# Attention block and gated recurrence block, each with a convolutional feed-forward

A Trainium2 kernel in Tile, and a series of changes to it. Each change is traced through the code, then its result is given.

The residual `x` stays in SBUF as 128 partitions by 16 feature blocks by 256 tokens in fp32. `Weights` streams weight units through five `ws` slots on the sync queue, ScalarE and VectorE split each one except those of `plan_raw` into a high and a low part, and TensorE runs three matmuls per split product into the three `mm` banks of PSUM. Most evacuation, the attention heads, the recurrence and the gated convolution are generators in `bg`; every fourth `bg.tick()` advances each of them once, in queue order, between the matmuls, and their own PSUM tiles use the five `bg` banks. The framework tracks reads and writes of each tile and adds the semaphore waits, a DMA's reader waiting for its full completion count. A tile takes its slot at its first write, once the readers of the slot's earlier tile are done.

## The inputs

The reference program's inputs, by name, type and shape:

~~~text
x: float32 [1, 256, 2048]
pre_mix_norm: float32 [1, 2048]
w_in: float32 [1, 2048, 5656]
lambda_q1: float32 [1, 64]
lambda_k1: float32 [1, 64]
lambda_q2: float32 [1, 64]
lambda_k2: float32 [1, 64]
diff_subln: float32 [1, 128]
cmp_pos_k: float32 [1, 32, 128]
cmp_pos_v: float32 [1, 32, 128]
cmp_k_w1: float32 [1, 4096, 256]
cmp_k_w2: float32 [1, 256, 128]
cmp_v_w1: float32 [1, 4096, 256]
cmp_v_w2: float32 [1, 256, 128]
rel_bias: float32 [32, 16]
w_out: float32 [1, 2048, 2048]
post_mix_norm: float32 [1, 2048]
pre_ffn_norm: float32 [1, 2048]
w_up: float32 [1, 2048, 11264]
conv_w: float32 [1, 3, 11264]
conv_b: float32 [1, 11264]
w_down: float32 [1, 5632, 2048]
post_ffn_norm: float32 [1, 2048]
hgrn_w_in_2: float32 [1, 2048, 10240]
hgrn_w_out_2: float32 [1, 2048, 2048]
hgrn_gnorm_2: float32 [1, 128]
hgrn_lower_bounds_2: float32 [2, 1, 2048]
sconv_w_in_2: float32 [0, 2048, 6144]
sconv_w_conv_2: float32 [0, 3, 2048]
sconv_w_out_2: float32 [0, 2048, 2048]
ffn_w_in_2: float32 [1, 2048, 11264]
ffn_w_conv_2: float32 [1, 3, 11264]
ffn_w_out_2: float32 [1, 5632, 2048]
norm_pre_mix_2: float32 [1, 2048]
norm_post_mix_2: float32 [1, 2048]
norm_pre_ffn_2: float32 [1, 2048]
norm_post_ffn_2: float32 [1, 2048]
~~~

## The kernel

This version passes the check below.

~~~python
import math
from collections import deque
from contextlib import ExitStack
import numpy as np
import concourse.bass as bass
import concourse.tile as tile
from concourse import mybir
from concourse._compat import with_exitstack
F32 = mybir.dt.float32
F32R = mybir.dt.float32r
I32 = mybir.dt.int32
AF = mybir.ActivationFunctionType
ALU = mybir.AluOpType
AX = mybir.AxisListType
P = 128
T = 256
D = 2048
KB = D // P
DFF = 5632
FB = DFF // P
EPS = 1e-6
NEG = -1e30
TINY = 1e-30
LAM_INIT = 0.8 - 0.6 * math.exp(-0.3 * 0)
NCMP = 15
UNIT = 1024
VW = [408, 384, 384, 384]
LEVELS = [1, 2, 4, 8, 16, 32, 64]
LOAD_AHEAD = 4
SPLIT_AHEAD = 2
TICK = 4
def view(t, off, dims):
    a = t if isinstance(t, bass.AP) else t[:]
    return bass.AP(tensor=a.tensor, offset=a.offset + off, ap=[list(a.ap[0])] + [list(d) for d in dims])
class Background:
    def __init__(self):
        self.tasks = deque()
        self.count = 0
    def add(self, gen):
        self.tasks.append(gen)
    def step(self):
        for _ in range(len(self.tasks)):
            g = self.tasks.popleft()
            try:
                next(g)
                self.tasks.append(g)
            except StopIteration:
                pass
    def tick(self):
        self.count += 1
        if self.count % TICK == 0:
            self.step()
    def flush(self):
        while self.tasks:
            self.step()
class Weights:
    def __init__(self, nc, units, ws, wh, wl):
        self.nc, self.units = nc, units
        self.ws, self.wh, self.wl = ws, wh, wl
        self.cur = self.loaded = self.done = 0
        self.raw, self.hi, self.lo = {}, {}, {}
    def load(self, i):
        ap, nkb, ncols, _ = self.units[i]
        t = self.ws.tile([P, UNIT], F32, name="ws")
        v = t[:, :nkb * ncols].rearrange("p (k c) -> p k c", k=nkb)
        dst = v if len(ap.shape) == 3 else v.rearrange("p (b k) c -> p b k c", b=2)
        self.nc.sync.dma_start(dst, ap)
        self.raw[i] = v
    def split(self, i):
        _, nkb, ncols, split = self.units[i]
        if not split:
            return
        n = nkb * ncols
        h = self.wh.tile([P, UNIT], F32R, name="wh")[:, :n].rearrange("p (k c) -> p k c", k=nkb)
        l = self.wl.tile([P, UNIT], F32R, name="wl")[:, :n].rearrange("p (k c) -> p k c", k=nkb)
        src = self.raw[i]
        self.nc.scalar.activation(h, src, AF.Copy)
        self.nc.vector.tensor_tensor(l, src, h, op=ALU.subtract)
        self.hi[i], self.lo[i] = h, l
    def ahead(self, i):
        while self.loaded < min(len(self.units), i + 1 + LOAD_AHEAD):
            self.load(self.loaded)
            self.loaded += 1
            if self.done < self.loaded - LOAD_AHEAD + SPLIT_AHEAD:
                self.split(self.done)
                self.done += 1
        while self.done < min(len(self.units), i + 1 + SPLIT_AHEAD):
            self.split(self.done)
            self.done += 1
    def take(self):
        i = self.cur
        self.cur += 1
        self.ahead(i)
        raw = self.raw.pop(i)
        if self.units[i][3]:
            return self.hi.pop(i), self.lo.pop(i)
        return raw, None
@with_exitstack
def two_blocks(ctx: ExitStack, tc: tile.TileContext, a: dict, out: bass.AP, dbg=None):
    nc = tc.nc
    bg = Background()
    const = ctx.enter_context(tc.tile_pool(name="const", bufs=1))
    small = ctx.enter_context(tc.tile_pool(name="small", bufs=4))
    ws_p = ctx.enter_context(tc.tile_pool(name="ws", bufs=5))
    wh_p = ctx.enter_context(tc.tile_pool(name="wh", bufs=3))
    wl_p = ctx.enter_context(tc.tile_pool(name="wl", bufs=3))
    act_p = ctx.enter_context(tc.tile_pool(name="acts", bufs=1))
    ps_mm = ctx.enter_context(tc.tile_pool(name="ps_mm", bufs=3, space=bass.MemoryType.PSUM))
    ps_bg = ctx.enter_context(tc.tile_pool(name="ps_bg", bufs=5, space=bass.MemoryType.PSUM))
    dram = ctx.enter_context(tc.tile_pool(name="dram", bufs=1, space=bass.MemoryType.DRAM))
    ctx.enter_context(tc.manual_schedule())
    def mm_ps():
        return ps_mm.tile([P, 512], F32, name="mm")
    def bg_ps():
        return ps_bg.tile([P, 512], F32, name="bg")
    units = []
    def plan_f(arr, idx, nkb=KB, step=8):
        for k in range(0, nkb, step):
            n = min(step, nkb - k)
            units.append((arr[idx, :, k:k + n, :], n, P, True))
    def plan_pair(arr):
        for k in range(0, KB, 4):
            units.append((arr[0:2, :, k:k + 4, :].rearrange("b p k c -> p b k c"), 8, P, True))
    def plan_raw(arr, b):
        for l in range(0, 32, 8):
            units.append((arr[b, :, l:l + 8, :], 8, P, False))
    def plan_v(arr, width):
        for k in range(0, KB, 2):
            units.append((arr[:, k:k + 2, :], 2, width, True))
    def plan_d(arr, idx):
        k = 0
        for n in (8, 8, 7, 7, 7, 7):
            units.append((arr[idx, :, k:k + n, :], n, P, True))
            k += n
    plan_pair(a["win_f"])
    for i in range(2, 8):
        plan_f(a["win_f"], i)
    plan_v(a["win_va"], VW[0])
    for w in (a["cw1k"], a["cw1v"]):
        for b in range(2):
            plan_raw(w, b)
    for i in range(8):
        if i in (1, 4, 5):
            plan_v(a["win_vb"][{1: 0, 4: 1, 5: 2}[i]], 384)
        for j in range(3):
            plan_f(a["win_f"], 8 + 3 * i + j)
    plan_pair(a["wout"])
    for i in range(2, KB):
        plan_f(a["wout"], i)
    def plan_ffn(up, down):
        plan_pair(up)
        for i in range(2, 2 * FB):
            plan_f(up, i)
        for i in range(KB):
            plan_d(down, i)
    plan_ffn(a["wup"], a["wdown"])
    plan_pair(a["hin"])
    plan_f(a["hin"], 2)
    plan_f(a["hin"], 3)
    for c in range(4):
        plan_v(a["hv"][c], 512)
        for i in range(4 * c, 4 * c + 4):
            if i > 0:
                for j in range(4):
                    plan_f(a["hin"], 4 * i + j)
    plan_pair(a["hout"])
    for i in range(2, KB):
        plan_f(a["hout"], i)
    plan_ffn(a["f2in"], a["f2out"])
    W = Weights(nc, units, ws_p, wh_p, wl_p)
    x = act_p.tile([P, KB, T], F32, name="x")
    def slot(s, name, dtype=F32R):
        return act_p.tile([P, KB, T], dtype, name=name, tag=s)
    W.load(0)
    W.loaded = 1
    for k in range(0, KB, 4):
        nc.scalar.dma_start(x[:, k:k + 4, :], a["xT"][:, k:k + 4, :])
    def load_const(name, shape, dtype=F32):
        t = const.tile(shape, dtype, name="c_" + name)
        nc.gpsimd.dma_start(t, a[name])
        return t
    gains = load_const("gains", [P, 8, KB])
    ident = load_const("ident", [P, P])
    convw = load_const("convw", [P, 2 * FB, 3])
    convb = load_const("convb", [P, 2 * FB])
    f2conv = load_const("f2conv", [P, 2 * FB, 3])
    ones = const.tile([P, P], F32, name="ones")
    nc.vector.memset(ones, 1.0)
    half = const.tile([P, 2], F32, name="half")
    nc.vector.memset(half, -0.5)
    G_PRE1, G_POST1, G_PREF1, G_POSTF1, G_PRE2, G_POST2, G_PREF2, G_POSTF2 = range(8)
    def mm3(ps, h, l, rh, rl, first, last):
        nc.tensor.matmul(ps, h, rh, start=first, stop=False)
        nc.tensor.matmul(ps, h, rl, start=False, stop=False)
        nc.tensor.matmul(ps, l, rh, start=False, stop=last)
    def block(src, nkb=KB, step=8):
        ps = mm_ps()[:, :T]
        k = 0
        sizes = [8, 8] if nkb == KB else [8, 8, 7, 7, 7, 7]
        for n in sizes:
            h, l = W.take()
            for j in range(n):
                mm3(ps, h[:, j, :], l[:, j, :], src[0][:, k, :], src[1][:, k, :], k == 0, k == nkb - 1)
                k += 1
                bg.tick()
        return ps
    def pair(src, before):
        pss = [mm_ps()[:, :T] for _ in range(2)]
        for k0 in range(0, KB, 4):
            h, l = W.take()
            for j in range(4):
                k = k0 + j
                before(k)
                for b, ps in enumerate(pss):
                    mm3(ps, h[:, 4 * b + j, :], l[:, 4 * b + j, :], src[0][:, k, :], src[1][:, k, :], k == 0, k == KB - 1)
                bg.tick()
        return pss
    def v_chunk(src, width):
        pss = [mm_ps() for _ in range(2)]
        for u in range(KB // 2):
            h, l = W.take()
            for j in range(2):
                k = 2 * u + j
                for t, ps in enumerate(pss):
                    xh = src[0][:, k, t * P:(t + 1) * P]
                    xl = src[1][:, k, t * P:(t + 1) * P]
                    o = ps[:, :width]
                    nc.tensor.matmul(o, xh, h[:, j, :], start=k == 0, stop=False)
                    nc.tensor.matmul(o, xh, l[:, j, :], start=False, stop=False)
                    nc.tensor.matmul(o, xl, h[:, j, :], start=False, stop=k == KB - 1)
                bg.tick()
                bg.tick()
                bg.tick()
        return pss
    def rsqrt_of(ps2, scale, name):
        ms = small.tile([P, 2], F32, name=name + "_ms")
        nc.vector.tensor_scalar(ms, ps2, scale, EPS, op0=ALU.mult, op1=ALU.add)
        r = small.tile([P, 2], F32, name=name + "_r")
        nc.gpsimd.tensor_tensor(r, ms, half, op=ALU.pow)
        return r
    def spread(r):
        dg = small.tile([P, 2, P], F32, name="dg", bufs=2)
        for t in range(2):
            nc.vector.tensor_scalar(dg[:, t, :], ident, r[:, t:t + 1], None, op0=ALU.mult)
        ps = bg_ps()[:, :T]
        nc.tensor.matmul(ps, ones, dg.rearrange("p a b -> p (a b)"), start=True, stop=True)
        return ps
    class Front:
        def __init__(self, g, h):
            self.g, self.h = g, h
            self.ps = bg_ps()
            self.sq = {}
            self.R = self.r = None
        def make(self, k):
            gk = gains[:, self.g, k:k + 1]
            nc.scalar.activation(self.h[0][:, k, :], x[:, k, :], AF.Copy, scale=gk)
            nc.vector.scalar_tensor_tensor(self.h[1][:, k, :], x[:, k, :], gk, self.h[0][:, k, :],
                                           op0=ALU.mult, op1=ALU.subtract)
            self.sq[k] = small.tile([P, T], F32, name="sq", bufs=3)
            nc.scalar.activation(self.sq[k], x[:, k, :], AF.Square)
        def stat(self, k):
            sq = self.sq.pop(k)
            for t in range(2):
                nc.tensor.matmul(self.ps[:, t:t + 1], sq[:, t * P:(t + 1) * P], ones[:, 0:1],
                                 start=k == 0 and t == 0, stop=k == KB - 1, skip_group_check=True)
        def finish(self):
            self.r = rsqrt_of(self.ps[:, 0:2], 1.0 / D, "front")
            ps = spread(self.r)
            self.R = fr_p.tile([P, T], F32, name="R")
            nc.scalar.activation(self.R, ps, AF.Copy)
    fr_p = ctx.enter_context(tc.tile_pool(name="fr", bufs=2))
    class Back:
        def __init__(self, g, yg):
            self.g, self.yg = g, yg
            self.acc = fr_p.tile([P, T], F32, name="acc", bufs=1)
        def evac(self, m, ps):
            nc.scalar.activation(self.yg[:, m, :], ps, AF.Copy, scale=gains[:, self.g, m:m + 1])
            sq = small.tile([P, T], F32, name="ysq", bufs=2)
            if m == 0:
                nc.scalar.activation(self.acc, ps, AF.Square)
                return
            nc.scalar.activation(sq, ps, AF.Square)
            if m < KB - 1:
                nc.vector.tensor_add(self.acc, self.acc, sq)
            else:
                self.last = sq
        def factor(self):
            ps = bg_ps()
            for t in range(2):
                for s in (self.acc, self.last):
                    nc.tensor.matmul(ps[:, t:t + 1], s[:, t * P:(t + 1) * P], ones[:, 0:1],
                                     start=s is self.acc, stop=s is self.last)
            return spread(rsqrt_of(ps[:, 0:2], 1.0 / D, "back"))
        def residual(self, R, k, n):
            y = self.yg[:, k:k + n, :]
            nc.vector.tensor_tensor(y, y, R[:, None, :].to_broadcast([P, n, T]), op=ALU.mult)
            nc.vector.tensor_add(x[:, k:k + n, :], x[:, k:k + n, :], y)
    GROUPS = {0: 1, 1: 1, 2: 2, 4: 4, 8: 4, 12: 4}
    def boundary(back, g, h):
        R = back.factor() if back else None
        fr = Front(g, h)
        made = [0]
        def upto(k):
            while made[0] <= min(k, KB - 1):
                m = made[0]
                if m in GROUPS and back:
                    back.residual(R, m, GROUPS[m])
                fr.make(m)
                made[0] += 1
        def before(k):
            upto(k + 2)
            if k >= 1:
                fr.stat(k - 1)
        pss = pair(h, before)
        fr.stat(KB - 1)
        fr.finish()
        return fr, pss
    def later(fn, *args, lag=1):
        def gen():
            for _ in range(lag):
                yield
            fn(*args)
        bg.add(gen())
    with ExitStack() as ph:
        ac = ph.enter_context(tc.tile_pool(name="ac", bufs=1))
        hhl = (slot("A", "hh"), slot("B", "hl"))
        mhl = (ac.tile([P, KB, T], F32R, name="mh"), ac.tile([P, KB, T], F32R, name="ml"))
        V = ac.tile([P, 2, sum(VW)], F32, name="V")
        kT = ac.tile([P, 2, 2, T], F32, name="kT")
        pos = ac.tile([P, 2, 32], F32, name="pos")
        nc.gpsimd.dma_start(pos, a["pos"])
        subln = ac.tile([P, 1], F32, name="subln")
        nc.gpsimd.dma_start(subln, a["subln"])
        lq = ac.tile([64, 4], F32, name="lq")
        nc.gpsimd.dma_start(lq, a["lq"])
        cmask = ac.tile([P, 2, 2, NCMP], F32, name="cmask")
        nc.gpsimd.dma_start(cmask, a["cmask"])
        kcc = ac.tile([P, 2 * NCMP], F32, name="kcc")
        vcc = ac.tile([NCMP, 2, P], F32, name="vcc")
        gate = ac.tile([P, 2, 24], F32, name="gate")
        lam = ac.tile([P, 1], F32, name="lam")
        g08 = ac.tile([P, 1], F32, name="g08")
        bias = ac.tile([P, 16, T], F32, name="bias")
        pcs = [ac.tile([P, 2, P], F32, name=f"pcs{i}") for i in range(2)]
        for t in pcs:
            nc.vector.memset(t, 0.0)
        cp = ExitStack()
        cm = cp.enter_context(tc.tile_pool(name="cm", bufs=1))
        kcs = cm.tile([P, 2, 2, T], F32, name="kcs")
        blkT = [cm.tile([P, 32, 2 * NCMP], F32, name=f"blkT{i}") for i in range(2)]
        cw2 = cm.tile([P, 2, 2, P], F32, name="cw2")
        nc.gpsimd.dma_start(cw2, a["cw2"])
        relx = cm.tile([33, 16], F32, name="relx")
        nc.vector.memset(relx[32:33, :], NEG)
        nc.gpsimd.dma_start(relx[0:32, :], a["relb"])
        onehot = cm.tile([33, 384], F32, name="onehot")
        nc.gpsimd.dma_start(onehot, a["onehot"])
        def setup_small():
            ps = bg_ps()
            nc.tensor.matmul(ps[:16, :384], relx, onehot, start=True, stop=True)
            row = cm.tile([16, 384], F32, name="row")
            nc.vector.tensor_copy(row, ps[:16, :384])
            scr = dram.tile([16, P, 384], F32, name="scr")
            nc.gpsimd.dma_start(scr, row[:, None, :].to_broadcast([16, P, 384]))
            s = scr[:]
            nc.gpsimd.dma_start(bias, bass.AP(tensor=s.tensor, offset=s.offset + 127,
                                              ap=[[383, P], [P * 384, 16], [1, T]]))
            prod = small.tile([64, 2], F32, name="lprod")
            nc.vector.tensor_mul(prod, lq[:, 0:2], lq[:, 2:4])
            ps2 = bg_ps()
            nc.tensor.matmul(ps2[:, 0:2], ones[:64, :], prod, start=True, stop=True)
            e = small.tile([P, 2], F32, name="lexp")
            nc.scalar.activation(e, ps2[:, 0:2], AF.Exp)
            nc.vector.tensor_tensor(lam, e[:, 0:1], e[:, 1:2], op=ALU.subtract)
            nc.vector.tensor_scalar(lam, lam, LAM_INIT, None, op0=ALU.add)
            nc.vector.tensor_scalar(g08, subln, 1.0 - LAM_INIT, None, op0=ALU.mult)
        later(setup_small, lag=2)
        fr, pss = boundary(None, G_PRE1, hhl)
        def evac(dst, ps, scale=1.0):
            nc.vector.scalar_tensor_tensor(dst, ps, scale, fr.R, op0=ALU.mult, op1=ALU.mult)
        def gather_blocks(i, g):
            src = kcs[:, i, g, :]
            nc.vector.tensor_tensor(
                blkT[i][:, :, g * NCMP:(g + 1) * NCMP],
                view(src, 0, [[1, 32], [16, NCMP]]),
                pos[:, i, :, None].to_broadcast([P, 32, NCMP]), op=ALU.add)
        def evac_cmp(i, g, ps):
            evac(kcs[:, i, g, :], ps)
            gather_blocks(i, g)
        evac_cmp(0, 0, pss[0])
        evac_cmp(0, 1, pss[1])
        for g in range(2):
            later(evac_cmp, 1, g, block(hhl))
        for s in range(2):
            for g in range(2):
                later(evac, kT[:, s, g, :], block(hhl))
        def evac_v(pss, c):
            o = sum(VW[:c])
            for t in range(2):
                nc.scalar.activation(V[:, t, o:o + VW[c]], pss[t][:, :VW[c]], AF.Copy,
                                     scale=fr.r[:, t:t + 1])
            if c == 0:
                nc.scalar.activation(gate, V[:, :, 0:24], AF.Exp, scale=-1.0)
                nc.vector.tensor_scalar(gate, gate, 1.0, None, op0=ALU.add)
                nc.vector.reciprocal(gate, gate)
        later(evac_v, v_chunk(hhl, VW[0]), 0)
        bg.flush()
        hT = []
        for i in range(2):
            hps = [mm_ps() for _ in range(2)] if i == 0 else [mm_ps(), bg_ps()]
            for b in range(2):
                l = 0
                for _ in range(4):
                    w, _n = W.take()
                    for j in range(8):
                        nc.tensor.matmul(hps[b][:, :2 * NCMP], w[:, j, :], blkT[i][:, l, :],
                                         start=l == 0, stop=l == 31)
                        l += 1
            h = cm.tile([P, 2, 2 * NCMP], F32, name=f"hT{i}")
            for b in range(2):
                nc.scalar.activation(h[:, b, :], hps[b][:, :2 * NCMP], AF.Gelu_apprx_tanh)
            hT.append(h)
        def finish_cmp():
            ps = bg_ps()
            for b in range(2):
                nc.tensor.matmul(ps[:, :2 * NCMP], cw2[:, 0, b, :], hT[0][:, b, :],
                                 start=b == 0, stop=b == 1)
            nc.vector.tensor_copy(kcc, ps[:, :2 * NCMP])
            for g in range(2):
                ps = bg_ps()
                for b in range(2):
                    nc.tensor.matmul(ps[:NCMP, :P], hT[1][:, b, g * NCMP:(g + 1) * NCMP],
                                     cw2[:, 1, b, :], start=b == 0, stop=b == 1)
                nc.vector.tensor_copy(vcc[:, g, :], ps[:NCMP, :P])
        finish_cmp()
        cp.close()
        hp = ExitStack()
        at = hp.enter_context(tc.tile_pool(name="at", bufs=2))
        q3 = hp.enter_context(tc.tile_pool(name="q3", bufs=3))
        VS = {0: 24, 1: 24 + 256 + 512}
        VD = [24 + 256 + P * i for i in range(4)] + [24 + 256 + 512 + 256 + P * i for i in range(4)]
        def softmax_stats(n):
            return (small.tile([P, n], F32, name="mx"), small.tile([P, n], F32, name="ng"),
                    small.tile([P, n], F32, name="sm"), small.tile([P, n], F32, name="rc"))
        def score_max(dst, ps, b, mx):
            nc.vector.tensor_tensor_reduce(dst, ps, b, scale=1.0, scalar=NEG * 2, op0=ALU.add,
                                           op1=ALU.max, accum_out=mx)
        def inverse(rc, sm):
            nc.vector.tensor_scalar(rc, sm, TINY, None, op0=ALU.max)
            nc.vector.reciprocal(rc, rc)
        def split_out(kb, src, ps_like, gain=None):
            hi, lo = mhl[0][:, kb, :], mhl[1][:, kb, :]
            if gain is None:
                nc.scalar.activation(hi, src, AF.Copy)
                nc.vector.tensor_tensor(lo, src, hi, op=ALU.subtract)
            else:
                nc.scalar.activation(hi, src, AF.Copy, scale=gain)
                nc.vector.scalar_tensor_tensor(lo, src, gain, hi, op0=ALU.mult, op1=ALU.subtract)
        def nsa_head(i, q):
            g = i // 4
            bh = bias[:, 8 + i, :]
            psA, psB = bg_ps(), bg_ps()
            for s in range(2):
                nc.tensor.matmul(psA[:, s * T:(s + 1) * T], q[:, P:], kT[:, s, g, :], start=True, stop=True)
                nc.tensor.matmul(psB[:, s * P:(s + 1) * P], q[:, :P], kT[:, s, g, :P], start=True, stop=True)
            for t in range(2):
                nc.tensor.matmul(psB[:, T + 16 * t:T + 16 * t + NCMP], q[:, t * P:(t + 1) * P],
                                 kcc[:, g * NCMP:(g + 1) * NCMP], start=True, stop=True)
            yield
            mx, ng, sm, rc = softmax_stats(6)
            s_ = at.tile([P, 2, 384], F32, name="s_", bufs=3)
            c_ = at.tile([P, 2, NCMP], F32, name="ncs")
            for t in range(2):
                score_max(c_[:, t, :], psB[:, T + 16 * t:T + 16 * t + NCMP], cmask[:, 0, t, :], mx[:, t:t + 1])
            for s in range(2):
                score_max(s_[:, s, :P], psB[:, s * P:(s + 1) * P], bh[:, P:], mx[:, 2 + 2 * s:3 + 2 * s])
                score_max(s_[:, s, P:], psA[:, s * T:(s + 1) * T], bh, mx[:, 3 + 2 * s:4 + 2 * s])
            nc.vector.tensor_scalar(ng, mx, -1.0, None, op0=ALU.mult)
            yield
            pc = pcs[i % 2]
            for t in range(2):
                nc.scalar.activation(c_[:, t, :], c_[:, t, :], AF.Exp, bias=ng[:, t:t + 1])
            for s in range(2):
                for t, (lo, hi) in enumerate(((0, P), (P, 384))):
                    j = 2 + 2 * s + t
                    nc.scalar.activation(s_[:, s, lo:hi], s_[:, s, lo:hi], AF.Exp, bias=ng[:, j:j + 1],
                                         accum_out=sm[:, j:j + 1])
            yield
            for t in range(2):
                nc.vector.tensor_tensor_reduce(c_[:, t, :], c_[:, t, :], cmask[:, 1, t, :], scale=1.0, scalar=0.0,
                                               op0=ALU.mult, op1=ALU.add, accum_out=sm[:, t:t + 1])
            inverse(rc, sm)
            rg = small.tile([P, 3, 2], F32, name="rg")
            nc.vector.tensor_mul(rg, rc.rearrange("p (s t) -> p s t", s=3),
                                 view(gate, 3 * i, [[1, 3], [24, 2]]))
            for t in range(2):
                nc.vector.tensor_scalar(pc[:, t, :NCMP], c_[:, t, :], rg[:, 0, t:t + 1], None, op0=ALU.mult)
            for s in range(2):
                for t, (lo, hi) in enumerate(((0, P), (P, 384))):
                    nc.vector.tensor_scalar(s_[:, s, lo:hi], s_[:, s, lo:hi], rg[:, 1 + s, t:t + 1], None,
                                            op0=ALU.mult)
            yield
            pT = []
            for s in range(2):
                ps = bg_ps()
                for j in range(3):
                    src = s_[:, s, (0, P, T)[j]:(0, P, T)[j] + P]
                    nc.tensor.transpose(ps[:, j * P:(j + 1) * P], src, ident)
                nc.tensor.transpose(ps[:, 384:], pc[:, s, :], ident)
                d = at.tile([P, 512], F32, name="pT", bufs=4)
                if s == 0:
                    nc.scalar.activation(d, ps, AF.Copy)
                else:
                    nc.vector.tensor_copy(d, ps)
                pT.append(d)
            yield
            po = bg_ps()[:, :T]
            for s in range(2):
                o = VS[g] + s * P
                nc.tensor.matmul(po, V[:, 0, o:o + P], pT[s][:, :T], start=s == 0, stop=False)
                nc.tensor.matmul(po[:, P:], V[:, 1, o:o + P], pT[s][:, T:384], start=False, stop=False)
            for t in range(2):
                nc.tensor.matmul(po[:, t * P:(t + 1) * P], vcc[:, g, :], pT[t][:NCMP, 384:], start=False,
                                 stop=t == 1)
            yield
            split_out(8 + i, po, None)
        def diff_head(i, qk):
            bh = bias[:, i, :]
            pss = [bg_ps() for _ in range(2)]
            for m in range(2):
                r = slice(64 * m, 64 * m + 64)
                nc.tensor.matmul(pss[m][:, P:384], qk[r, 0, P:], qk[r, 1, :], start=True, stop=True)
                nc.tensor.matmul(pss[m][:, :P], qk[r, 0, :P], qk[r, 1, :P], start=True, stop=True)
            yield
            mx, ng, sm, rc = softmax_stats(4)
            s_ = at.tile([P, 2, 384], F32, name="s_", bufs=3)
            for m in range(2):
                score_max(s_[:, m, :P], pss[m][:, :P], bh[:, P:], mx[:, 2 * m:2 * m + 1])
                score_max(s_[:, m, P:], pss[m][:, P:384], bh, mx[:, 2 * m + 1:2 * m + 2])
            nc.vector.tensor_scalar(ng, mx, -1.0, None, op0=ALU.mult)
            yield
            for m in range(2):
                for t, (lo, hi) in enumerate(((0, P), (P, 384))):
                    j = 2 * m + t
                    nc.scalar.activation(s_[:, m, lo:hi], s_[:, m, lo:hi], AF.Exp, bias=ng[:, j:j + 1],
                                         accum_out=sm[:, j:j + 1])
            yield
            inverse(rc, sm)
            nc.vector.tensor_scalar(rc[:, 2:4], rc[:, 2:4], lam, -1.0, op0=ALU.mult, op1=ALU.mult)
            for t, (lo, hi) in enumerate(((0, P), (P, 384))):
                nc.vector.tensor_scalar(s_[:, 1, lo:hi], s_[:, 1, lo:hi], rc[:, 2 + t:3 + t], None, op0=ALU.mult)
                nc.vector.scalar_tensor_tensor(s_[:, 0, lo:hi], s_[:, 0, lo:hi], rc[:, t:t + 1], s_[:, 1, lo:hi],
                                               op0=ALU.mult, op1=ALU.add)
            yield
            ps = bg_ps()
            for j in range(3):
                o = (0, P, T)[j]
                nc.tensor.transpose(ps[:, j * P:(j + 1) * P], s_[:, 0, o:o + P], ident)
            aT = at.tile([P, 512], F32, name="pT", bufs=4)
            nc.scalar.activation(aT[:, :384], ps[:, :384], AF.Copy)
            yield
            po = bg_ps()
            v = slice(VD[i], VD[i] + P)
            nc.tensor.matmul(po[:, :P], aT[:, :P], V[:, 0, v], start=True, stop=True)
            nc.tensor.matmul(po[:, P:T], aT[:, P:T], V[:, 0, v], start=True, stop=False)
            nc.tensor.matmul(po[:, P:T], aT[:, T:384], V[:, 1, v], start=False, stop=True)
            yield
            yield from head_norm(po, lambda pt: split_out(i, pt, None, g08))
        def head_norm(po, use):
            ss = small.tile([P, 2], F32, name="hss")
            on = at.tile([P, 2, P], F32, name="on")
            for t in range(2):
                nc.scalar.activation(on[:, t, :], po[:, t * P:(t + 1) * P], AF.Square, accum_out=ss[:, t:t + 1])
            rs = rsqrt_of(ss, 1.0 / P, "head")
            yield
            for t in range(2):
                nc.scalar.activation(on[:, t, :], po[:, t * P:(t + 1) * P], AF.Copy, scale=rs[:, t:t + 1])
            yield
            pt = bg_ps()[:, :T]
            for t in range(2):
                nc.tensor.transpose(pt[:, t * P:(t + 1) * P], on[:, t, :], ident)
            yield
            use(pt)
        def start_nsa(i, ps):
            q = q3.tile([P, T], F32, name="nq")
            evac(q, ps, P ** -0.5)
            bg.add(nsa_head(i, q))
        def start_diff(i, ps, qk, j):
            evac(qk[:, j, :], ps, 64 ** -0.5 if j == 0 else 1.0)
            if j == 1:
                bg.add(diff_head(i, qk))
        for i in range(8):
            if i in (1, 4, 5):
                c = {1: 1, 4: 2, 5: 3}[i]
                later(evac_v, v_chunk(hhl, VW[c]), c)
            later(start_nsa, i, block(hhl))
            qk = q3.tile([P, 2, T], F32, name="dqk")
            later(start_diff, i, block(hhl), qk, 0)
            later(start_diff, i, block(hhl), qk, 1)
        bg.flush()
        hp.close()
        yp = ph.enter_context(tc.tile_pool(name="y1", bufs=1))
        back = Back(G_POST1, yp.tile([P, KB, T], F32, name="yg"))
        pss = pair(mhl, lambda k: None)
        later(back.evac, 0, pss[0])
        later(back.evac, 1, pss[1])
        for m in range(2, KB):
            ps = block(mhl)
            if m < KB - 1:
                later(back.evac, m, ps)
            else:
                bg.flush()
                back.evac(m, ps)
        hhl = (slot("A", "hh"), slot("B", "hl"))
        fr, pss = boundary(back, G_PREF1, hhl)
    def ffn(hhl, fr, pss, cw, cb, centred, gp):
        with ExitStack() as ph:
            fc = ph.enter_context(tc.tile_pool(name="fc", bufs=1))
            ft = ph.enter_context(tc.tile_pool(name="ft", bufs=3))
            z0 = 1 if centred else 2
            zs = [fc.tile([P, T + 2], F32, name=f"z{i}") for i in range(3)]
            for z in zs:
                nc.vector.memset(z[:, 0:z0], 0.0)
                if centred:
                    nc.vector.memset(z[:, T + 1:], 0.0)
            ahl = (fc.tile([P, FB, T], F32R, name="ah"), fc.tile([P, FB, T], F32R, name="al"))
            gated = {}
            def conv(i, ps):
                z = zs[i % 3]
                nc.vector.tensor_tensor(z[:, z0:z0 + T], ps, fr.R, op=ALU.mult)
                u = ft.tile([P, T], F32, name="u")
                taps = [(0, 0), (1, 1), (2, 2)]
                j, o = taps[2]
                if cb is not None:
                    nc.vector.tensor_scalar(u, z[:, o:o + T], cw[:, i, j:j + 1], cb[:, i:i + 1],
                                            op0=ALU.mult, op1=ALU.add)
                else:
                    nc.vector.tensor_scalar(u, z[:, o:o + T], cw[:, i, j:j + 1], None, op0=ALU.mult)
                for j, o in taps[:2]:
                    nc.vector.scalar_tensor_tensor(u, z[:, o:o + T], cw[:, i, j:j + 1], u,
                                                   op0=ALU.mult, op1=ALU.add)
                return u
            def gate_task(i, ps):
                yield
                u = conv(i, ps)
                s = ft.tile([P, T], F32, name="s", bufs=2)
                nc.scalar.activation(s, u, AF.Silu if centred else AF.Gelu_apprx_tanh)
                gated[i // 2] = s
            def up_task(i, ps):
                yield
                u = conv(i, ps)
                f = i // 2
                nc.vector.tensor_mul(u, gated.pop(f), u)
                nc.scalar.activation(ahl[0][:, f, :], u, AF.Copy)
                yield
                nc.vector.tensor_tensor(ahl[1][:, f, :], u, ahl[0][:, f, :], op=ALU.subtract)
            bg.add(gate_task(0, pss[0]))
            bg.add(up_task(1, pss[1]))
            for i in range(2, 2 * FB):
                ps = block(hhl)
                bg.add((up_task if i % 2 else gate_task)(i, ps))
            bg.flush()
            back = Back(gp, slot("A", "yg", F32))
            for m in range(KB):
                ps = block(ahl, FB)
                if m < KB - 1:
                    later(back.evac, m, ps)
                else:
                    bg.flush()
                    back.evac(m, ps)
        return back
    back = ffn(hhl, fr, pss, convw, convb, False, G_POSTF1)
    with ExitStack() as ph:
        hc = ph.enter_context(tc.tile_pool(name="hc", bufs=1))
        hp = ExitStack()
        ht = hp.enter_context(tc.tile_pool(name="ht", bufs=2))
        hhl = (slot("B", "hh"), hc.tile([P, KB, T], F32R, name="hl2"))
        fr, pss = boundary(back, G_PRE2, hhl)
        mhl = (slot("A", "mh"), hc.tile([P, KB, T], F32R, name="ml2"))
        masks = hc.tile([P, len(LEVELS), P], I32, name="masks")
        nc.gpsimd.dma_start(masks, a["masks"])
        gn = hc.tile([P, 1], F32, name="gn")
        nc.gpsimd.dma_start(gn, a["gnorm"])
        lbr = hc.tile([P, 2, KB], F32, name="lbr")
        nc.gpsimd.dma_start(lbr, a["lbr"])
        lb = hc.tile([P, 2, KB], F32, name="lb")
        lb1 = hc.tile([P, 2, KB], F32, name="lb1")
        def lower_bounds():
            e = ht.tile([P, 2, KB], F32, name="lbe", bufs=1)
            nc.vector.tensor_tensor(e, lbr, lbr, op=ALU.subtract)
            nc.scalar.activation(e, e, AF.Exp)
            s = ht.tile([P, 2, KB], F32, name="lbs", bufs=1)
            nc.vector.reciprocal(s, e)
            nc.vector.tensor_mul(s, s, e)
            nc.vector.tensor_tensor(lb, s, s, op=ALU.subtract)
            nc.vector.tensor_scalar(lb1, lb, -1.0, 1.0, op0=ALU.mult, op1=ALU.add)
        lower_bounds()
        def head_norm2(po, use):
            ss = small.tile([P, 2], F32, name="hss2")
            on = ht.tile([P, 2, P], F32, name="on2")
            for t in range(2):
                nc.scalar.activation(on[:, t, :], po[:, t * P:(t + 1) * P], AF.Square, accum_out=ss[:, t:t + 1])
            rs = rsqrt_of(ss, 1.0 / P, "head2")
            yield
            for t in range(2):
                nc.scalar.activation(on[:, t, :], po[:, t * P:(t + 1) * P], AF.Copy, scale=rs[:, t:t + 1])
            yield
            pt = bg_ps()[:, :T]
            for t in range(2):
                nc.tensor.transpose(pt[:, t * P:(t + 1) * P], on[:, t, :], ident)
            yield
            use(pt)
        def recur(h, raw, vt, vo):
            lv = ht.tile([P, 4, T], F32, name="lv")
            sig = ht.tile([P, 4, T], F32, name="sig", bufs=3)
            sg, tot = sig[:, 0:2, :], sig[:, 2:4, :]
            nc.scalar.activation(sig, raw, AF.Sigmoid)
            yield
            nc.vector.tensor_mul(sg, raw[:, 0:2, :], sg)
            q = sg[:, 0, :]
            for d in range(2):
                nc.scalar.activation(tot[:, d, :], tot[:, d, :], AF.Identity,
                                     scale=lb1[:, d, h:h + 1], bias=lb[:, d, h:h + 1])
            yield
            nc.vector.tensor_scalar(view(lv, 0, [[3 * T, 2], [1, T]]), tot, -1.0, 1.0, op0=ALU.mult, op1=ALU.add)
            ks = ht.tile([P, T], F32, name="ks")
            nc.vector.tensor_add(ks, lv[:, 0, :], lv[:, 3, :])
            nc.vector.tensor_mul(lv[:, 1, :], q, tot[:, 1, :])
            nc.vector.tensor_mul(lv[:, 2, :], q, tot[:, 0, :])
            M = ht.tile([P, 2, T], F32, name="M")
            Md = view(M, 0, [[T + P, 2], [1, P]])
            yield
            ps = bg_ps()
            for t in range(2):
                nc.tensor.matmul(ps[:, t * P:(t + 1) * P], ks[:, t * P:(t + 1) * P], q[:, t * P:(t + 1) * P],
                                 start=True, stop=True)
            nc.scalar.activation(Md, ps[:, :T].rearrange("p (t s) -> p t s", t=2), AF.Copy)
            for n, m in enumerate(LEVELS):
                ps = bg_ps()
                nb = P // (2 * m)
                for t in range(2):
                    for kp, qp, o in ((0, 2, m), (3, 1, 0)):
                        nc.tensor.matmul(view(ps, t * P + o, [[2 * m, nb], [1, m]]), lv[:, kp, t * P:(t + 1) * P],
                                         view(lv, qp * T + t * P + o, [[2 * m, nb], [1, m]]), start=True, stop=True)
                nb2 = T // (2 * m)
                nt = ht.tile([P, 2, nb2], F32, name=f"tot{m}")
                tv = tot if m == 1 else last
                nc.vector.tensor_mul(nt, tv[:, :, 0::2], tv[:, :, 1::2])
                nc.vector.copy_predicated(Md, masks[:, n:n + 1, :].to_broadcast([P, 2, P]),
                                          ps[:, :T].rearrange("p (t s) -> p t s", t=2))
                up_v = view(lv, 0, [[2 * T + m, 2], [2 * m, 2 * nb2], [1, m]])
                tv_f = tv.rearrange("p a b -> p (a b)")
                nc.vector.tensor_tensor(up_v, up_v, view(tv_f, 1, [[-1, 2], [2, 2 * nb2], [0, m]]), op=ALU.mult)
                last = nt
                yield
            ps = bg_ps()
            nc.tensor.matmul(ps[:, :P], lv[:, 0, :P], lv[:, 2, P:], start=True, stop=True)
            nc.tensor.matmul(ps[:, P:T], lv[:, 3, P:], lv[:, 1, :P], start=True, stop=True)
            nc.scalar.activation(view(M, P, [[1, T]]), ps[:, :T], AF.Copy)
            yield
            po = bg_ps()
            for t in range(2):
                for s in range(2):
                    nc.tensor.matmul(po[:, t * P:(t + 1) * P], M[:, s, t * P:(t + 1) * P], vt[:, s, vo:vo + P],
                                     start=s == 0, stop=s == 1)
            yield
            def use(pt):
                u = ht.tile([P, T], F32, name="ou")
                nc.vector.scalar_tensor_tensor(u, pt, gn, sg[:, 1, :], op0=ALU.mult, op1=ALU.mult)
                nc.scalar.activation(mhl[0][:, h, :], u, AF.Copy)
                nc.vector.tensor_tensor(mhl[1][:, h, :], u, mhl[0][:, h, :], op=ALU.subtract)
            yield from head_norm2(po, use)
        raws = {}
        def evac_h(h, j, ps):
            if j == 0:
                raws[h] = ht.tile([P, 4, T], F32, name="raw")
            nc.vector.tensor_tensor(raws[h][:, (0, 2, 3, 1)[j], :], ps, fr.R, op=ALU.mult)
        def evac_hv(pss, vt):
            for t in range(2):
                nc.scalar.activation(vt[:, t, :], pss[t], AF.Copy, scale=fr.r[:, t:t + 1])
        evac_h(0, 0, pss[0])
        evac_h(0, 1, pss[1])
        for j in range(2, 4):
            later(evac_h, 0, j, block(hhl))
        for c in range(4):
            vt = ht.tile([P, 2, 512], F32, name="vt")
            later(evac_hv, v_chunk(hhl, 512), vt)
            for h in range(4 * c, 4 * c + 4):
                if h > 0:
                    for j in range(4):
                        later(evac_h, h, j, block(hhl))
                def go(h=h, vt=vt):
                    bg.add(recur(h, raws.pop(h), vt, (h % 4) * P))
                later(go, lag=2)
        bg.flush()
        hp.close()
        yp = ph.enter_context(tc.tile_pool(name="hy", bufs=1))
        back = Back(G_POST2, yp.tile([P, KB, T], F32, name="yg"))
        pss = pair(mhl, lambda k: None)
        later(back.evac, 0, pss[0])
        later(back.evac, 1, pss[1])
        for m in range(2, KB):
            ps = block(mhl)
            if m < KB - 1:
                later(back.evac, m, ps)
            else:
                bg.flush()
                back.evac(m, ps)
        hhl = (slot("A", "hh"), slot("B", "hl"))
        fr, pss = boundary(back, G_PREF2, hhl)
    back = ffn(hhl, fr, pss, f2conv, None, True, G_POSTF2)
    R = back.factor()
    for k in range(0, KB, 4):
        back.residual(R, k, 4)
        nc.sync.dma_start(out[:, k:k + 4, :], x[:, k:k + 4, :])
def _constants():
    delta = 255 - np.arange(384)
    n = np.maximum(delta, 0)
    nf = np.maximum(n, 1).astype(np.float32)
    big = 16 + (np.log(nf / np.float32(16)) / np.float32(math.log(8.0)) * np.float32(16)).astype(np.int32)
    bucket = np.where(n < 16, n, np.minimum(big, 31))
    onehot = np.zeros((33, 384), np.float32)
    onehot[np.where(delta >= 0, bucket, 32), np.arange(384)] = 1.0
    q = np.arange(T).reshape(2, P)
    seen = (16 * np.arange(NCMP) + 31)[None, None, :] <= q[:, :, None]
    cmask = np.stack([np.where(seen, 0.0, NEG), seen], 0).astype(np.float32).transpose(2, 0, 1, 3)
    i, j = np.arange(P)[:, None], np.arange(P)[None, :]
    masks = np.stack([((i // (2 * m)) == (j // (2 * m))) & ((i // m) != (j // m)) for m in LEVELS], 1)
    return {
        "onehot": onehot, "cmask": np.ascontiguousarray(cmask),
        "masks": np.ascontiguousarray(masks.astype(np.int32)), "ident": np.eye(P, dtype=np.float32),
    }
def _layout(v):
    def blocks(w, nkb=KB):
        return w.reshape(nkb, P, -1, P).transpose(2, 1, 0, 3)
    def rows(w):
        return w.reshape(-1, P, w.shape[-1]).transpose(1, 0, 2)
    def feats(g):
        return g.reshape(-1, P).T
    o = {}
    o["xT"] = rows(v["x"][0].T)
    w = v["w_in"][0]
    dq, dk, dv, nq, kc, vc, ks, vs, kw, vw, g = np.split(
        w, np.cumsum([1024, 1024, 1024, 1024, 256, 256, 256, 256, 256, 256]), axis=1)
    fb = [kc, vc, ks, kw] + [m[:, P * i:P * i + P] for i in range(8) for m in (nq, dq, dk)]
    o["win_f"] = blocks(np.concatenate(fb, 1))
    cols = np.concatenate([g, vs[:, :P], vw[:, :P], dv[:, :512], vs[:, P:], vw[:, P:], dv[:, 512:]], 1)
    cols = rows(cols)
    o["win_va"] = cols[:, :, :VW[0]]
    o["win_vb"] = cols[:, :, VW[0]:].reshape(P, KB, 3, 384).transpose(2, 0, 1, 3)
    for n, name in (("cw1k", "cmp_k_w1"), ("cw1v", "cmp_v_w1")):
        o[n] = v[name][0].reshape(32, P, 2, P).transpose(2, 1, 0, 3)
    o["cw2"] = np.stack([rows(v["cmp_k_w2"][0]), rows(v["cmp_v_w2"][0])], 1)
    o["pos"] = np.stack([v["cmp_pos_k"][0].T, v["cmp_pos_v"][0].T], 1)
    o["subln"] = v["diff_subln"][0][:, None]
    o["lq"] = np.stack([v["lambda_q1"][0], v["lambda_q2"][0], v["lambda_k1"][0], v["lambda_k2"][0]], 1)
    o["relb"] = v["rel_bias"]
    o["gains"] = np.stack([feats(v[n][0]) for n in (
        "pre_mix_norm", "post_mix_norm", "pre_ffn_norm", "post_ffn_norm",
        "norm_pre_mix_2", "norm_post_mix_2", "norm_pre_ffn_2", "norm_post_ffn_2")], 1)
    o["wout"] = blocks(v["w_out"][0])
    def paired(w):
        return np.stack([w[..., :DFF].reshape(-1, FB, P), w[..., DFF:].reshape(-1, FB, P)], 2)
    o["wup"] = blocks(paired(v["w_up"][0]).reshape(D, 2 * DFF))
    o["convw"] = paired(v["conv_w"][0]).reshape(3, 2 * FB, P).transpose(2, 1, 0)
    o["convb"] = paired(v["conv_b"]).reshape(2 * FB, P).T
    o["wdown"] = blocks(v["w_down"][0], FB)
    w = v["hgrn_w_in_2"][0]
    parts = [w[:, D * j:D * j + D].reshape(D, KB, P) for j in (0, 1, 2, 4)]
    o["hin"] = blocks(np.stack(parts, 2).reshape(D, 4 * D))
    o["hv"] = rows(w[:, 3 * D:4 * D]).reshape(P, KB, 4, 512).transpose(2, 0, 1, 3)
    o["hout"] = blocks(v["hgrn_w_out_2"][0])
    o["lbr"] = v["hgrn_lower_bounds_2"].reshape(2, KB, P).transpose(2, 0, 1)
    o["gnorm"] = v["hgrn_gnorm_2"][0][:, None]
    o["f2in"] = blocks(paired(v["ffn_w_in_2"][0]).reshape(D, 2 * DFF))
    o["f2conv"] = paired(v["ffn_w_conv_2"][0]).reshape(3, 2 * FB, P).transpose(2, 1, 0)
    o["f2out"] = blocks(v["ffn_w_out_2"][0], FB)
    return {k: np.ascontiguousarray(x) for k, x in o.items()}
def kernel(**inputs):
    import concourse.bacc as bacc
    from concourse.bass_utils import run_bass_kernel_spmd
    arrays = _layout({k: np.asarray(v) for k, v in inputs.items()})
    arrays.update(_constants())
    nc = bacc.Bacc("TRN2", target_bir_lowering=False, num_devices=1)
    aps = {k: nc.dram_tensor(f"in_{k}", v.shape, mybir.dt.from_np(v.dtype), kind="ExternalInput").ap()
           for k, v in arrays.items()}
    out = nc.dram_tensor("out_0", (P, KB, T), F32, kind="ExternalOutput").ap()
    with tile.TileContext(nc) as tc:
        two_blocks(tc, aps, out)
    r = run_bass_kernel_spmd(nc, [{f"in_{k}": v for k, v in arrays.items()}], core_ids=[0])
    got = r.results[0]["out_0"]
    return np.ascontiguousarray(got.transpose(2, 1, 0).reshape(1, T, D))
~~~

## The check

Each version is built for the chip and then run in the instruction-level simulator with its race detector on. The run must end, and the outputs must be finite and agree with the reference within bounds. A version can fail by a data race (a PSUM bank conflict among them), a semaphore race, a deadlock, NaN or inf, wrong values, a read of memory that it has not written, or a refusal by the build. The simulator fills memory that was never written with NaN and refuses most reads of bytes that still belong to an earlier tile. Tile gives a tile its slot at its first write; tiles of one tag take their slots in the order in which the code first writes them, while other ready work may be reordered; a deadlock over slots is found when the kernel is built.

## Change 1, to the kernel above

~~~diff
--- before.py
+++ after.py
@@ -360,11 +360,11 @@
             nc.tensor.matmul(ps[:16, :384], relx, onehot, start=True, stop=True)
             row = cm.tile([16, 384], F32, name="row")
             nc.vector.tensor_copy(row, ps[:16, :384])
-            scr = dram.tile([16, P, 384], F32, name="scr")
-            nc.gpsimd.dma_start(scr, row[:, None, :].to_broadcast([16, P, 384]))
+            scr = dram.tile([16, 384], F32, name="scr")
+            nc.gpsimd.dma_start(scr, row)
             s = scr[:]
             nc.gpsimd.dma_start(bias, bass.AP(tensor=s.tensor, offset=s.offset + 127,
-                                              ap=[[383, P], [P * 384, 16], [1, T]]))
+                                              ap=[[-1, P], [384, 16], [1, T]]))
             prod = small.tile([64, 2], F32, name="lprod")
             nc.vector.tensor_mul(prod, lq[:, 0:2], lq[:, 2:4])
             ps2 = bg_ps()
@@ -374,7 +374,7 @@
             nc.vector.tensor_tensor(lam, e[:, 0:1], e[:, 1:2], op=ALU.subtract)
             nc.vector.tensor_scalar(lam, lam, LAM_INIT, None, op0=ALU.add)
             nc.vector.tensor_scalar(g08, subln, 1.0 - LAM_INIT, None, op0=ALU.mult)
-        later(setup_small, lag=2)
+        setup_small()
         fr, pss = boundary(None, G_PRE1, hhl)
         def evac(dst, ps, scale=1.0):
             nc.vector.scalar_tensor_tensor(dst, ps, scale, fr.R, op0=ALU.mult, op1=ALU.mult)
~~~

The change stores one copy of `row` per head in `scr` instead of 128, reads it into `bias` with a partition step of -1, and calls `setup_small` directly instead of queueing it. Two things are to be checked: whether the new read of `scr` gives `bias` the same elements and is ordered after the write, and whether `setup_small` finds its inputs and its PSUM slots when issued before `boundary`.

The old read starts at element 127 and steps `[[383, P], [P * 384, 16], [1, T]]`. Since 383p is 384p - p, partition p reads copy p at column 127 - p + t. The new `scr` has 16 rows of 384, and `[[-1, P], [384, 16], [1, T]]` reaches 384h + 127 - p + t, the same column of head h. The indices run from 0 to 6142, inside 6144 elements. Both DMAs access the tensor of `scr`, so the read waits for the write's completion. Elements and order are right.

The form of the read is what breaks. Its source lies in DRAM, and dim 0 takes 128 steps of -1 to feed the 128 partitions of `bias`. The compiler accepts a backward step through DRAM only in a dim after the first.

At the second place, `relx`, `onehot`, `lq` and `subln` are loaded by lines above the call, and no `bg` tile has yet been written, so `ps` and `ps2` take two of five free slots. That holds, but the DMA into `bias` cannot be compiled, so the build stops there.

Verdict: the build refuses it.

Result: the version was refused by the build.

~~~text
ValueError: I-153: neuron-cc cannot compile the DMA traced at kernel.py:366. Its source access pattern on scr_151 is [[-1, 128], [384, 16], [1, 256]] ([step, count] in elements, after Bass reshaped it to match the other side), starting at element 127. Dim 0 has a step of -1, and only a later dim may step backwards through DRAM. Issue one DMA for each step of dim 0, or copy in forward order and reorder afterwards (a matmul with a flipped identity reverses the partitions of finite values).
  line 890, in kernel: r = run_bass_kernel_spmd(nc, [{f"in_{k}": v for k, v in arrays.items()}], core_ids=[0])
~~~

## Change 2, to the kernel above

~~~diff
--- before.py
+++ after.py
@@ -643,6 +643,8 @@
             def gate_task(i, ps):
                 yield
                 u = conv(i, ps)
+                yield
+                yield
                 s = ft.tile([P, T], F32, name="s", bufs=2)
                 nc.scalar.activation(s, u, AF.Silu if centred else AF.Gelu_apprx_tanh)
                 gated[i // 2] = s
@@ -650,7 +652,11 @@
                 yield
                 u = conv(i, ps)
                 f = i // 2
+                while f not in gated:
+                    yield
                 nc.vector.tensor_mul(u, gated.pop(f), u)
+                yield
+                yield
                 nc.scalar.activation(ahl[0][:, f, :], u, AF.Copy)
                 yield
                 nc.vector.tensor_tensor(ahl[1][:, f, :], u, ahl[0][:, f, :], op=ALU.subtract)
~~~

The change adds two yields to `gate_task` before `s`, a wait in `up_task` until `gated` holds its entry, and two yields before the copy into `ahl[0]`. Two things are to be checked: whether the three slots of `u` cover every tile still to be read in the new issue order, and whether each `up_task` multiplies by its own `s`, with the wait always ending.

A block gives 16 ticks, hence four steps. `gate_task(0)` and `up_task(1)` both start in block 2: step 2 writes their `u` tiles, step 4 reads the first into `s` and multiplies the second, and block 3 issues the copy at step 2 and the subtraction at step 3. For i from 2 to 86, task i writes `u` at step 2 of block i+1, and `bg.flush()` runs task 87. A gate reads it last at step 4 of that block, an `up_task` at step 1 of block i+2. Tile i+3 takes the slot of tile i no earlier than step 2 of block i+4, and tile 4 takes that of tile 1 at step 2 of block 5. Every last read is issued before the reuse, so three slots suffice. Likewise the `s` of index f is multiplied in block 2f+2, before gate 2f+4 writes that slot again in block 2f+5.

`gated` is keyed by `i // 2`, so gate 2f and up 2f+1 share one entry. For f = 0 the gate stands first in the queue and sets it in step 4, just before `up_task(1)` looks again. Every later gate has finished in block 2f+1, before `up_task(2f+1)` is added, so its wait makes no turn. Each wait ends on its own `s`.

Verdict: it passes the check.

Result: the version passed the check.

## Change 3, on top of change 2

~~~diff
--- before.py
+++ after.py
@@ -643,8 +643,6 @@
             def gate_task(i, ps):
                 yield
                 u = conv(i, ps)
-                yield
-                yield
                 s = ft.tile([P, T], F32, name="s", bufs=2)
                 nc.scalar.activation(s, u, AF.Silu if centred else AF.Gelu_apprx_tanh)
                 gated[i // 2] = s
~~~

The change removes the two yields between `conv` and the activation in `gate_task`, while `up_task` keeps its wait on `gated` and its later yields. Two things are to be checked: whether the slots of `u` and `s` are released by reads issued before the writes that reuse them, and whether each entry of `gated` is set before its `up_task` pops it.

Each block gives four steps. A gate now writes `u` and reads it into `s` in its second step, which is step 2 of block i+1, or of block 2 for gate 0. An `up_task` writes `u` and multiplies in its second step, copies to `ahl[0]` in its fourth and subtracts in its fifth, so its last read falls at step 1 of block i+2, or in `bg.flush()` for i = 87. Tile i+3 of `u` is first written at step 2 of block i+4 or later, after that read. The `s` of index f is read by the multiply in block 2f+2, or in the flush for f = 43. The tile that reuses its slot belongs to index f+2 and is written in block 2f+5. All releases are issued before the reusing writes, so no slot waits on later work.

For f = 0 both tasks share block 2. `step` runs the queue from the left, and `gate_task(0)` was added first, so step 2 sets `gated[0]` before `up_task(1)` tests it. For other f the gate ends in block 2f+1, and `up_task` is added only after that block. Each `pop` finds its entry, and the `while` never turns.

Verdict: it passes the check.

Result: the version passed the check.

## Change 4, to the kernel above

~~~diff
--- before.py
+++ after.py
@@ -374,7 +374,7 @@
             nc.vector.tensor_tensor(lam, e[:, 0:1], e[:, 1:2], op=ALU.subtract)
             nc.vector.tensor_scalar(lam, lam, LAM_INIT, None, op0=ALU.add)
             nc.vector.tensor_scalar(g08, subln, 1.0 - LAM_INIT, None, op0=ALU.mult)
-        later(setup_small, lag=2)
+        setup_small()
         fr, pss = boundary(None, G_PRE1, hhl)
         def evac(dst, ps, scale=1.0):
             nc.vector.scalar_tensor_tensor(dst, ps, scale, fr.R, op0=ALU.mult, op1=ALU.mult)
~~~

The change calls `setup_small` directly before `boundary`, where it was queued in `bg` with a lag of two. Two things are to be checked: whether the two `bg_ps` tiles of `setup_small` are released by work that can finish without anything issued later, and whether `relx`, `onehot`, `lq` and `subln` are fully written before the instructions of `setup_small` read them.

The `bg` pool has five slots, and a tile takes one at its first write. No earlier line writes a `bg` tile, so `ps` and `ps2` take two free ones. `nc.vector.tensor_copy(row, ps[:16, :384])` is the only reader of `ps`, and the `AF.Exp` activation the only reader of `ps2`. Each needs one matmul, whose inputs come from lines above. `Front` then takes one slot for `self.ps` and one in `spread`, which makes four. No release depends on anything issued later.

`relx` has 33 rows: the memset fills row 32 and the DMA of `relb` fills rows 0 to 31. `onehot`, `lq` and `subln` are each filled by one whole DMA, and `ones` by a memset. All stand above the call, and the framework makes each reader wait for them. The DMA page of the Trainium skill states that a full completion count means the data has landed. The same tracking orders `row` before the DMA into `scr`, and that DMA before the read into `bias`. No unwritten byte is read and no wait points forward.

Verdict: it passes the check.

Result: the version passed the check.
